# Mamba-2 layer: norms, split-precision projections, convolution, chunked scan, gating, residual

A Trainium2 kernel in Tile, and a series of changes to it. Each change is traced through the code, then its result is given.

The kernel runs one Mamba-2 layer over 512 tokens, and each fp32 operand of the large products is split into a high and a low F32R part whose three matmuls add up in PSUM. A first loop accumulates the B and C projections of group 0 while `x` is loaded, scaled, split and squared into `sx`. The main loop then walks the other 78 of the 80 entries of `seq` with 16 steps each, and `add` places the norm, the `dt` chain and the per-unit scan stages at chosen steps between the projection matmuls. Most scan tiles share one to three slots per tag, and a tile's first write waits until the earlier tile in its slot has had all its accesses. The last phase adds eight output blocks, scaled by `ry`, and the residual into `acc`, then applies the final norm.

## The inputs

The reference program's inputs, by name, type and shape:

~~~text
x: float32 [1, 512, 2048]
ln_g: float32 [1, 2048]
final_g: float32 [2048]
ssm_w_in: float32 [1, 2048, 10304]
ssm_conv_w: float32 [1, 4, 6144]
ssm_conv_b: float32 [1, 6144]
ssm_dt_bias: float32 [1, 64]
ssm_a_log: float32 [1, 64]
ssm_d: float32 [1, 64]
ssm_norm_g: float32 [1, 4096]
ssm_w_out: float32 [1, 4096, 2048]
pool_w_in: float32 [0, 2048, 8192]
pool_w_group: float32 [0, 4, 1024, 1024]
pool_scale: float32 [0, 4096]
pool_w_out: float32 [0, 4096, 2048]
~~~

## The kernel

This version passes the check below.

~~~python
from contextlib import ExitStack
import numpy as np
import concourse.bass as bass
import concourse.tile as tile
from concourse import mybir
from concourse._compat import with_exitstack
from concourse.masks import make_identity
F32 = mybir.dt.float32
F32R = mybir.dt.float32r
AF = mybir.ActivationFunctionType
ALU = mybir.AluOpType
MANUAL = {mybir.EngineType.PE, mybir.EngineType.SP}
P = 128
L = 512
DM = 2048
KT = DM // P
DI = 4096
G = 8
H = 64
HD = 64
NC = L // P
UPG = 4
NU = G * UPG
EPS = 1e-6
@with_exitstack
def mamba_layer(ctx: ExitStack, tc: tile.TileContext, d: dict, out: bass.AP):
    nc = tc.nc
    V, S, T, Q = nc.vector, nc.scalar, nc.tensor, nc.gpsimd
    sl = slice(None)
    ctx.enter_context(tc.manual_schedule(engines=MANUAL))
    const = ctx.enter_context(tc.tile_pool(name="const", bufs=1))
    wp = ctx.enter_context(tc.tile_pool(name="wp", bufs=3))
    yp0 = ctx.enter_context(tc.tile_pool(name="yp0", bufs=2))
    dram = ctx.enter_context(tc.tile_pool(name="dram", bufs=1, space=bass.MemoryType.DRAM))
    def psum(name, bufs):
        return tc.tile_pool(name=name, bufs=bufs, space=bass.MemoryType.PSUM)
    ps_mm = ctx.enter_context(psum("ps_mm", 2))
    ph1 = ExitStack()
    sp = ph1.enter_context(tc.tile_pool(name="ssd", bufs=1))
    phx = ExitStack()
    xp = phx.enter_context(tc.tile_pool(name="xhat", bufs=1, side="right"))
    ps_tr = ph1.enter_context(psum("ps_tr", 2))
    ps_yd = ph1.enter_context(psum("ps_yd", 1))
    ps_yo = ph1.enter_context(psum("ps_yo", 1))
    ps_st = ph1.enter_context(psum("ps_st", 1))
    lng = const.tile([P, KT], F32, name="lng")
    S.dma_start(lng, d["lng"])
    one = const.tile([P, 1], F32, name="one")
    V.memset(one, 1.0)
    S.activation(one, one, AF.Identity)
    par = const.tile([P, 48 * 5 + 2 * NU], F32, name="par")
    convw = par[:, 0:192].rearrange("p (t k) -> p t k", k=4)
    convb = par[:, 192:240]
    dskip = par[:, 240:240 + NU]
    ng = par[:, 240 + NU:240 + 2 * NU]
    dab = const.tile([P, 2 * H], F32, name="dab")
    dtb, expa = dab[:, 0:H], dab[:, H:2 * H]
    def load_piece(src, shape, parts=1):
        raw = wp.tile(shape, F32, name="raw", bufs=2)
        n = shape[1] // parts
        for i in range(parts):
            nc.sync.dma_start(raw[:, i * n:(i + 1) * n, :], src[:, i * n:(i + 1) * n, :])
        return raw
    def split_piece(raw, shape, parts=1):
        hi = wp.tile(shape, F32R, name="hi")
        lo = wp.tile(shape, F32R, name="lo")
        n = shape[1] // parts
        for i in range(parts):
            c = slice(i * n, (i + 1) * n)
            S.copy(out=hi[:, c, :], in_=raw[:, c, :])
            V.tensor_tensor(out=lo[:, c, :], in0=raw[:, c, :], in1=hi[:, c, :], op=ALU.subtract)
        return hi, lo
    def rsqrt_small(dst, ssq, pool, n, width, tag, bufs=1):
        v = pool.tile([P, width], F32, name=f"{tag}_v", bufs=bufs)
        V.tensor_scalar(out=v, in0=ssq, scalar1=1.0 / n, scalar2=EPS, op0=ALU.mult, op1=ALU.add)
        r = pool.tile([P, width], F32, name=f"{tag}_r", bufs=bufs)
        S.activation(r, v, AF.Sqrt)
        V.reciprocal(r, r)
        t = pool.tile([P, width], F32, name=f"{tag}_t", bufs=bufs)
        V.tensor_tensor(out=t, in0=r, in1=r, op=ALU.mult)
        V.tensor_tensor(out=t, in0=t, in1=v, op=ALU.mult)
        V.tensor_scalar(out=t, in0=t, scalar1=-0.5, scalar2=1.5, op0=ALU.mult, op1=ALU.add)
        V.tensor_tensor(out=dst, in0=r, in1=t, op=ALU.mult)
    yscr = [dram.tile([P, UPG, L], F32, name=f"yscr{g}") for g in range(G)]
    cscr = dram.tile([H, L], F32, name="cscr")
    escr = dram.tile([H, 2 * P], F32, name="escr")
    seq = [("B", 0), ("C", 0)]
    for u in range(NU):
        if u % UPG == UPG - 1 and u + 1 < NU:
            seq += [("B", (u + 1) // UPG), ("C", (u + 1) // UPG)]
        seq += [("x", u), ("z", u)]
    tile_of = {"z": 0, "x": 32, "B": 64, "C": 72}
    at = {s: i for i, s in enumerate(seq)}
    WSH = [P, 8, P]
    OSH = [P, 2, L]
    NP = 2 * len(seq)
    pieces = {}
    def w_src(n):
        kind, i = seq[n // 2]
        return d["wi"][tile_of[kind] + i, :, (n % 2) * 8:(n % 2) * 8 + 8, :]
    def get_piece(n):
        if n in pieces:
            return
        if n < NP:
            pieces[n] = split_piece(load_piece(w_src(n), WSH), WSH)
        else:
            kb, s, k2 = (n - NP) // 8, (n - NP) // 2 % 4, n % 2
            if kb < G - 1:
                pieces[n] = split_piece(load_piece(d["wo"][kb, s, :, 2 * k2:2 * k2 + 2, :], OSH), OSH)
    xh = [xp.tile([P, L], F32R, name=f"xh{k}") for k in range(KT)]
    xl = [xp.tile([P, L], F32R, name=f"xl{k}") for k in range(KT)]
    xr2 = [sp.tile([P, L + 3], F32, name=f"xr{i}") for i in range(2)]
    xbuf = [("csb", 2, 0), ("csb", 2, 0), ("m", 1, 0), ("msh", 1, 0), ("msl", 1, 0)]
    def load_x(k2):
        name, bufs, _ = xbuf[k2 % 5]
        raw = sp.tile([P, 2, L], F32, name=name, bufs=bufs)
        n = 2 if k2 else 1
        for j in range(0, 2, n):
            nc.sync.dma_start(raw[:, j:j + n, :], d["xT"][:, 2 * k2 + j:2 * k2 + j + n, :])
        return raw
    def split_x(k2, raw):
        for j in range(2):
            k = 2 * k2 + j
            S.activation(xh[k], raw[:, j, :], AF.Identity, scale=lng[:, k:k + 1])
            V.scalar_tensor_tensor(out=xl[k], in0=raw[:, j, :], scalar=lng[:, k:k + 1],
                                   in1=xh[k].bitcast(F32), op0=ALU.mult, op1=ALU.subtract)
    sx = const.tile([P, L], F32, name="sx")
    def square_x(k2, raw):
        S.activation(raw, raw, AF.Square)
        for j in range(2):
            if k2 + j == 0:
                V.tensor_copy(out=sx, in_=raw[:, 0, :])
            else:
                V.tensor_tensor(out=sx, in0=sx, in1=raw[:, j, :], op=ALU.add)
    def mm_k(ps, w, k8, k):
        hi, lo = w
        T.matmul(ps, hi[:, k8, :], xh[k], start=k == 0, stop=False)
        T.matmul(ps, hi[:, k8, :], xl[k], start=False, stop=False)
        T.matmul(ps, lo[:, k8, :], xh[k], start=False, stop=k == KT - 1)
    ps_bc = ps_yd.tile([P, 2, L], F32, name="yd")
    w0, raws, xraw = {}, {}, {}
    def bc_raw(t, half):
        raws[t, half] = wp.tile(WSH, F32, name="raw", bufs=2)
        w0[t, half] = (wp.tile(WSH, F32R, name="hi"), wp.tile(WSH, F32R, name="lo"))
    def bc_load(t, half, c):
        nc.sync.dma_start(raws[t, half][:, c, :], w_src(2 * t + half)[:, c, :])
    def bc_split(t, half, c):
        raw, (hi, lo) = raws[t, half], w0[t, half]
        S.copy(out=hi[:, c, :], in_=raw[:, c, :])
        V.tensor_tensor(out=lo[:, c, :], in0=raw[:, c, :], in1=hi[:, c, :], op=ALU.subtract)
    q0, q1 = slice(0, 4), slice(4, 8)
    for t in range(2):
        bc_raw(t, 0)
    bc_load(0, 0, q0)
    xraw[0] = load_x(0)
    bc_load(1, 0, q0)
    xraw[1] = load_x(1)
    bc_load(0, 0, q1)
    bc_load(1, 0, q1)
    xraw[2] = load_x(2)
    for k in range(KT):
        if k == 0:
            bc_split(0, 0, q0)
            split_x(0, xraw[0])
            bc_split(1, 0, q0)
        elif k % 2 == 0:
            split_x(k // 2, xraw[k // 2])
        if k % 2 == 0:
            square_x(k // 2, xraw.pop(k // 2))
        if k == 2:
            for t in range(2):
                bc_split(t, 0, q1)
            xraw[3] = load_x(3)
        if k == 4:
            for t in range(2):
                bc_raw(t, 1)
                bc_load(t, 1, sl)
                if t == 0:
                    xraw[4] = load_x(4)
            xraw[5] = load_x(5)
        if k == 6:
            for t in range(2):
                bc_split(t, 1, q0)
            xraw[6] = load_x(6)
            xraw[7] = load_x(7)
        if k == 8:
            for t in range(2):
                bc_split(t, 1, q1)
        if k == 10:
            nc.sync.dma_start(par, d["par"])
            get_piece(4)
            nc.sync.dma_start(dab, d["dab"].partition_broadcast(P))
        if k == 12:
            get_piece(5)
        for t in range(2):
            mm_k(ps_bc[:, t, :], w0[t, k // 8], k % 8, k)
    ident = const.tile([P, P], F32, name="ident")
    make_identity(nc, ident)
    mask = const.tile([P, 3, P], F32, name="mask")
    Q.memset(mask, 1.0)
    for i in (0, 2):
        Q.affine_select(out=mask[:, i, :], in_=mask[:, i, :], compare_op=ALU.is_ge, fill=0.0, base=0,
                        pattern=[[1, P]], channel_multiplier=-1)
    tri = mask[:, 0, :]
    ones = const.tile([P, P], F32, name="ones")
    Q.memset(ones, 1.0)
    for x in xr2:
        Q.memset(x[:, 0:3], 0.0)
    rtok = const.tile([P, NC], F32, name="rtok")
    rbc = const.tile([P, L], F32, name="rbc")
    def x_norm():
        pssq = ps_tr.tile([P, L], F32, name="tr")
        for c in range(NC):
            T.matmul(pssq[:, c:c + 1], sx[:, c * P:(c + 1) * P], ones[:, 0:1], start=True, stop=True)
        rsqrt_small(rtok, pssq[:, 0:NC], const, DM, NC, "rx")
        diag = sp.tile([P, NC, P], F32, name="xs", bufs=2)
        for c in range(NC):
            V.tensor_scalar(out=diag[:, c, :], in0=ident, scalar1=rtok[:, c:c + 1], scalar2=None, op0=ALU.mult)
        def rest():
            prb = ps_tr.tile([P, L], F32, name="tr")
            for c in range(NC):
                T.matmul(prb[:, c * P:(c + 1) * P], ones, diag[:, c, :], start=True, stop=True)
            V.tensor_copy(out=rbc, in_=prb)
        return rest
    dt = const.tile([P, NC, H], F32, name="dt")
    cs = const.tile([P, NC, H], F32, name="cs")
    wl = const.tile([P, NC, H], F32, name="wl")
    win = const.tile([P, 2, H], F32, name="win")
    dts = {}
    def dt_load():
        wd = load_piece(d["wdt"], [P, KT, HD])
        wa = [sp.tile([P, KT // 2, P], F32R, name=n) for n in ("msh", "msl")]
        for i in range(2):
            c = slice(i * 8, i * 8 + 8)
            S.copy(out=wa[i][:, :, 0:H], in_=wd[:, c, :])
            V.tensor_tensor(out=wa[i][:, :, H:P], in0=wd[:, c, :], in1=wa[i][:, :, 0:H], op=ALU.subtract)
        dts["w"] = wa
    def dt_mm():
        ps = ps_tr.tile([P, L], F32, name="tr")
        for k in range(KT):
            w = dts["w"][k // 8][:, k % 8, :]
            T.matmul(ps, w, xh[k], start=k == 0, stop=False)
            T.matmul(ps, w, xl[k], start=False, stop=k == KT - 1)
        dr = sp.tile([P, L], F32, name="xs", bufs=2)
        V.tensor_tensor(out=dr, in0=ps, in1=rbc, op=ALU.mult)
        dts["r"] = dr
    def dt_softplus():
        pt = ps_tr.tile([P, NC, P], F32, name="tr")
        for c in range(NC):
            T.transpose(pt[:, c, :], dts["r"][:, c * P:(c + 1) * P], ident)
        t0 = sp.tile([P, NC, H], F32, name="z", bufs=2)
        t1 = sp.tile([P, NC, H], F32, name="y", bufs=2)
        t2 = sp.tile([P, NC, H], F32, name="z", bufs=2)
        V.tensor_tensor(out=t0, in0=pt[:, :, 0:H], in1=dtb.unsqueeze(1).to_broadcast([P, NC, H]), op=ALU.add)
        V.tensor_tensor(out=t0, in0=pt[:, :, H:P], in1=t0, op=ALU.add)
        V.scalar_tensor_tensor(out=t1, in0=t0, scalar=-1.0, in1=t0, op0=ALU.mult, op1=ALU.max)
        S.activation(t1, t1, AF.Exp, scale=-1.0)
        V.tensor_scalar(out=t2, in0=t1, scalar1=2.0, scalar2=None, op0=ALU.add)
        V.reciprocal(t2, t2)
        V.tensor_tensor(out=t1, in0=t1, in1=t2, op=ALU.mult)
        V.tensor_tensor(out=t2, in0=t1, in1=t1, op=ALU.mult)
        q = sp.tile([P, NC, H], F32, name="y", bufs=2)
        V.tensor_scalar(out=q, in0=t2, scalar1=1.0 / 17, scalar2=None, op0=ALU.mult)
        for n in (15, 13, 11, 9, 7, 5, 3):
            V.scalar_tensor_tensor(out=q, in0=q, scalar=1.0 / n, in1=t2, op0=ALU.add, op1=ALU.mult)
        V.scalar_tensor_tensor(out=q, in0=q, scalar=1.0, in1=t1, op0=ALU.add, op1=ALU.mult)
        V.tensor_scalar(out=t0, in0=t0, scalar1=0.0, scalar2=None, op0=ALU.max)
        V.scalar_tensor_tensor(out=dt, in0=q, scalar=2.0, in1=t0, op0=ALU.mult, op1=ALU.add)
        S.activation(expa, expa, AF.Exp)
        V.scalar_tensor_tensor(out=t1, in0=dt, scalar=-1.0, in1=expa.unsqueeze(1).to_broadcast([P, NC, H]),
                               op0=ALU.mult, op1=ALU.mult)
        dts["a"] = t1
    def dt_sums():
        pc = ps_tr.tile([P, NC, H], F32, name="tr")
        T.matmul(pc, tri, dts["a"], start=True, stop=True)
        V.tensor_copy(out=cs, in_=pc)
        pl = ps_tr.tile([P, NC, H], F32, name="tr")
        T.matmul(pl, ones, dts["a"], start=True, stop=True)
        V.tensor_tensor(out=wl, in0=pl, in1=cs, op=ALU.subtract)
        V.tensor_tensor(out=win[:, 0, :], in0=pl[:, 1, :], in1=wl[:, 0, :], op=ALU.add)
        V.tensor_copy(out=win[:, 1, :], in_=wl[:, 1, :])
        S.activation(win, win, AF.Exp)
    def dt_spread():
        pct = ps_tr.tile([H, NC, P], F32, name="tr")
        for c in range(NC):
            T.transpose(pct[:, c, :], cs[:, c, :], ident)
        cst = sp.tile([H, NC, P], F32, name="z", bufs=2)
        V.tensor_copy(out=cst, in_=pct)
        nc.sync.dma_start(cscr, cst.rearrange("h c l -> h (c l)"))
        ec = sp.tile([H, 2, P], F32, name="y", bufs=2)
        S.activation(ec[:, 0, :], cst[:, 2, :], AF.Exp)
        S.activation(ec[:, 1, :], cst[:, 3, :], AF.Exp, bias=cst[:, 2, P - 1:P])
        nc.sync.dma_start(escr, ec.rearrange("h c l -> h (c l)"))
    nconv = [0]
    def conv_silu(ps, t, name, bufs):
        xr = xr2[nconv[0] % 2]
        nconv[0] += 1
        V.tensor_tensor(out=xr[:, 3:L + 3], in0=ps, in1=rbc, op=ALU.mult)
        ca = sp.tile([P, L], F32, name=name, bufs=bufs)
        V.tensor_scalar(out=ca, in0=xr[:, 3:L + 3], scalar1=convw[:, t, 3:4], scalar2=convb[:, t:t + 1],
                        op0=ALU.mult, op1=ALU.add)
        for k in range(3):
            V.scalar_tensor_tensor(out=ca, in0=xr[:, k:k + L], scalar=convw[:, t, k:k + 1], in1=ca,
                                   op0=ALU.mult, op1=ALU.add)
        S.activation(ca, ca, AF.Silu)
        return ca
    def split(src, shape, name, bufs=1):
        hi = sp.tile(shape, F32R, name=name + "h", bufs=bufs)
        lo = sp.tile(shape, F32R, name=name + "l", bufs=bufs)
        S.copy(out=hi, in_=src)
        V.tensor_tensor(out=lo, in0=src, in1=hi, op=ALU.subtract)
        return hi, lo
    def mm3(o, a, b, sa, sb):
        T.matmul(o, a[0][sa], b[0][sb], start=True, stop=False)
        T.matmul(o, a[0][sa], b[1][sb], start=False, stop=False)
        T.matmul(o, a[1][sa], b[0][sb], start=False, stop=True)
    gr = [dict() for _ in range(G)]
    un = [dict() for _ in range(NU)]
    def g_b(g, ps):
        gr[g]["Bs"] = conv_silu(ps, 32 + g, "bc", 2)
        gr[g]["B"] = split(gr[g]["Bs"], [P, L], "bs")
    def g_bt(g):
        pbt = ps_tr.tile([P, 2, P], F32, name="tr")
        for c in range(2):
            T.transpose(pbt[:, c, :], gr[g]["Bs"][:, c * P:(c + 1) * P], ident)
        gr[g]["Bt"] = split(pbt, [P, 2, P], "bt", 2)
    def g_c(g, ps):
        gr[g]["C"] = split(conv_silu(ps, 40 + g, "bc", 2), [P, L], "cst", 2)
    def g_cb(g):
        cbm = sp.tile([P, 2, 3, P], F32, name="cbm")
        for i in range(2):
            pcb = ps_tr.tile([P, 3, P], F32, name="tr")
            s0 = slice(i * 2 * P, i * 2 * P + P)
            s1 = slice(i * 2 * P + P, (i + 1) * 2 * P)
            l2 = slice(i * 2 * P, (i + 1) * 2 * P)
            mm3(pcb[:, 0:2, :], gr[g]["B"], gr[g]["C"], (sl, s0), (sl, l2))
            mm3(pcb[:, 2, :], gr[g]["B"], gr[g]["C"], (sl, s1), (sl, s1))
            V.tensor_tensor(out=cbm[:, i], in0=pcb, in1=mask, op=ALU.mult)
        gr[g]["cbm"] = cbm
    def u_load(u):
        csb = sp.tile([P, 2, L], F32, name="csb", bufs=2)
        nc.sync.dma_start(csb, cscr[2 * u:2 * u + 2, :].partition_broadcast(P))
        ecs = sp.tile([P, 2 * P], F32, name="ecs", bufs=3)
        for hh in range(2):
            nc.sync.dma_start(ecs[hh * HD:hh * HD + HD, :], escr[2 * u + hh, :].partition_broadcast(HD))
        un[u]["csb"], un[u]["ecs"] = csb, ecs
    def u_decay(u):
        csb, h0, cbm = un[u]["csb"], 2 * u, gr[u // UPG]["cbm"]
        m = sp.tile([P, 2, 6 * P], F32, name="m")
        ma = m[:, :, 0:4 * P].rearrange("p c (h l) -> p c h l", h=2)
        mb = m[:, :, 4 * P:6 * P].rearrange("p c (h l) -> p c h l", h=2)
        for i in range(2):
            for hh in range(2):
                h = h0 + hh
                la = csb[:, hh, i * 2 * P:i * 2 * P + P]
                lb = csb[:, hh, i * 2 * P + P:(i + 1) * 2 * P]
                V.tensor_scalar(out=ma[:, i, hh, 0:P], in0=la, scalar1=cs[:, 2 * i, h:h + 1], scalar2=0.0,
                                op0=ALU.subtract, op1=ALU.min)
                V.tensor_scalar(out=ma[:, i, hh, P:2 * P], in0=lb, scalar1=wl[:, 2 * i, h:h + 1], scalar2=0.0,
                                op0=ALU.add, op1=ALU.min)
                V.tensor_scalar(out=mb[:, i, hh, :], in0=lb, scalar1=cs[:, 2 * i + 1, h:h + 1], scalar2=0.0,
                                op0=ALU.subtract, op1=ALU.min)
        S.activation(m, m, AF.Exp)
        for i in range(2):
            V.tensor_tensor(out=ma[:, i], in0=ma[:, i], op=ALU.mult,
                            in1=cbm[:, i, 0:2, :].rearrange("p b l -> p (b l)").unsqueeze(1).to_broadcast([P, 2, 2 * P]))
            V.tensor_tensor(out=mb[:, i], in0=mb[:, i], op=ALU.mult,
                            in1=cbm[:, i, 2, :].unsqueeze(1).to_broadcast([P, 2, P]))
        un[u]["ms"] = split(m, [P, 2, 6 * P], "ms")
    def u_x(u, ps):
        un[u]["xs"] = conv_silu(ps, u, "xs", 2)
    def u_xt(u):
        xs, h0 = un[u]["xs"], 2 * u
        pt = ps_tr.tile([P, NC, 2, HD], F32, name="tr")
        for c in range(NC):
            T.transpose(pt[:, c], xs[:, c * P:(c + 1) * P], ident)
        xd = sp.tile([P, NC, 2, HD], F32, name="xd")
        V.tensor_tensor(out=xd, in0=pt, in1=dt[:, :, h0:h0 + 2].unsqueeze(3).to_broadcast([P, NC, 2, HD]),
                        op=ALU.mult)
        xw = sp.tile([P, 2, 2, HD], F32, name="xw")
        V.tensor_tensor(out=xw, in0=xd[:, 0:2],
                        in1=win[:, :, h0:h0 + 2].unsqueeze(3).to_broadcast([P, 2, 2, HD]), op=ALU.mult)
        un[u]["xws"] = split(xw, [P, 2, 2, HD], "xws")
        un[u]["xdt"] = split(xd, [P, NC, 2, HD], "xdt")
    def u_state(u):
        pst = ps_st.tile([P, 2 * HD], F32, name="st")
        Bt, xw = gr[u // UPG]["Bt"], un[u]["xws"]
        terms = [(Bt[0], xw[0]), (Bt[0], xw[1]), (Bt[1], xw[0])]
        for c in range(2):
            for i, (a, b) in enumerate(terms):
                T.matmul(pst, a[:, c, :], b[:, c].rearrange("p h d -> p (h d)"), start=c + i == 0, stop=c + i == 3)
        un[u]["sts"] = split(pst, [P, 2 * HD], "sts")
    def u_yd(u, i):
        if i == 0:
            un[u]["pyd"] = ps_yd.tile([P, 2, 2, 2 * P], F32, name="yd")
        pyd, xs = un[u]["pyd"], un[u]["xs"]
        x, m = un[u]["xdt"], un[u]["ms"]
        terms = [(x[0], m[0]), (x[0], m[1]), (x[1], m[0])]
        for j, (a, b) in enumerate(terms):
            T.matmul(pyd[:, i].rearrange("p h l -> p (h l)"), a[:, 2 * i].rearrange("p h d -> p (h d)"),
                     b[:, i, 0:4 * P], start=j == 0, stop=False)
        for j, (a, b) in enumerate(terms):
            T.matmul(pyd[:, i, :, P:2 * P], a[:, 2 * i + 1].rearrange("p h d -> p (h d)"),
                     b[:, i, 4 * P:6 * P].rearrange("p (h l) -> p h l", h=2), start=False, stop=j == 2)
        if i == 1:
            y = sp.tile([P, L], F32, name="y", bufs=2)
            for hh in range(2):
                r = slice(hh * HD, hh * HD + HD)
                V.scalar_tensor_tensor(out=y[r].rearrange("p (c l) -> p c l", c=2),
                                       in0=xs[r].rearrange("p (c l) -> p c l", c=2),
                                       scalar=dskip[r, u:u + 1], in1=pyd[r, :, hh, :],
                                       op0=ALU.mult, op1=ALU.add)
            un[u]["y"] = y
    def u_z(u, ps):
        z = sp.tile([P, L], F32, name="z", bufs=2)
        V.tensor_tensor(out=z, in0=ps, in1=rbc, op=ALU.mult)
        S.activation(z, z, AF.Silu)
        un[u]["z"] = z
    def u_yo(u):
        y, ecs = un[u]["y"], un[u]["ecs"]
        pyo = ps_yo.tile([P, 2 * P], F32, name="yo")
        mm3(pyo, un[u]["sts"], gr[u // UPG]["C"], (sl,), (sl, slice(2 * P, L)))
        V.tensor_tensor(out=ecs, in0=pyo, in1=ecs, op=ALU.mult)
        V.tensor_tensor(out=y[:, 2 * P:L], in0=y[:, 2 * P:L], in1=ecs, op=ALU.add)
        V.tensor_tensor(out=y, in0=y, in1=un[u]["z"], op=ALU.mult)
        nc.sync.dma_start(yscr[u // UPG][:, u % UPG, :], y)
        sq = sp.tile([P, L], F32, name="z", bufs=2)
        if u == 0:
            S.activation(sx, y, AF.Square)
        else:
            S.activation(sq, y, AF.Square)
            V.tensor_tensor(out=sx, in0=sx, in1=sq, op=ALU.add)
    ev = {}
    def add(step, f, *a):
        ev.setdefault(step, []).append((f, a))
    for g in range(G):
        b = at["B", g] * KT
        if g:
            add(b + 25, g_bt, g)
            add(b + 52, g_cb, g)
    for u in range(NU):
        b = at["x", u] * KT
        if u > 1:
            add(b - 14, u_load, u)
            add(b + (5 if u > 2 else 14), u_decay, u)
            add(b + 25, u_xt, u)
            add(b + 33, u_state, u)
            add(b + 34, u_yd, u, 0)
            add(b + 36, u_yd, u, 1)
            add(b + 42, u_yo, u)
        elif u == 1:
            add(b + 13, u_load, u)
            add(b + 25, u_xt, u)
            add(b + 31, u_decay, u)
            add(b + 33, u_state, u)
            add(b + 44, u_yd, u, 0)
            add(b + 45, u_yd, u, 1)
            add(b + 48, u_yo, u)
        else:
            add(b + 45, u_xt, u)
            add(b + 52, u_decay, u)
            add(b + 53, u_state, u)
            add(b + 61, u_yd, u, 0)
            add(b + 62, u_yd, u, 1)
            add(b + 66, u_yo, u)
    def run(step):
        for f, a in ev.pop(step, ()):
            f(*a)
    def finish(n, ps):
        kind, i = seq[n]
        {"B": g_b, "C": g_c, "x": u_x, "z": u_z}[kind](i, ps)
    def load_y(kb, pool):
        yh, yl = [], []
        for k2 in range(2):
            yr = pool.tile([P, 2, L], F32, name="yr", bufs=1)
            nc.sync.dma_start(yr, yscr[kb][:, 2 * k2:2 * k2 + 2, :])
            h = pool.tile([P, 2, L], F32R, name="yh", bufs=2)
            lo = pool.tile([P, 2, L], F32R, name="yl", bufs=2)
            for j in range(2):
                kk = kb * 4 + k2 * 2 + j
                S.activation(h[:, j, :], yr[:, j, :], AF.Identity, scale=ng[:, kk:kk + 1])
                V.scalar_tensor_tensor(out=lo[:, j, :], in0=yr[:, j, :], scalar=ng[:, kk:kk + 1],
                                       in1=h[:, j, :].bitcast(F32), op0=ALU.mult, op1=ALU.subtract)
                yh.append(h[:, j, :])
                yl.append(lo[:, j, :])
        return yh, yl
    ys = {}
    def first_y():
        ys[0] = load_y(0, yp0)
    add(len(seq) * KT - 60, first_y)
    b0 = 2 * KT
    st = {}
    def norm_a():
        st["rest"] = x_norm()
    def norm_b():
        st["rest"]()
        finish(0, ps_bc[:, 0, :])
        finish(1, ps_bc[:, 1, :])
    add(b0 + 3, dt_load)
    add(b0 + 5, norm_a)
    add(b0 + 14, norm_b)
    add(b0 + 16, dt_mm)
    add(b0 + 17, g_bt, 0)
    add(b0 + 20, dt_softplus)
    add(b0 + 24, g_cb, 0)
    add(b0 + 42, dt_sums)
    add(b0 + 44, dt_spread)
    add(b0 + 44, u_load, 0)
    for n in range(2, len(seq)):
        ps = None
        for k in range(KT):
            if k % 8 == 0:
                get_piece(2 * n + k // 8 + 2)
            run(n * KT + k)
            if ps is None:
                ps = ps_mm.tile([P, L], F32, name="mm")
            mm_k(ps, pieces[2 * n + k // 8], k % 8, k)
            if k % 8 == 7:
                del pieces[2 * n + k // 8]
        finish(n, ps)
    phx.close()
    op = ctx.enter_context(tc.tile_pool(name="op", bufs=1, side="right"))
    acc = [op.tile([P, DM], F32, name=f"acc{t}") for t in range(NC)]
    step = len(seq) * KT
    def mm_o(ps, y, w, t):
        tt = slice(t * P, (t + 1) * P)
        for k in range(4):
            hi, lo = w[k // 2]
            hi, lo = hi[:, k % 2, :], lo[:, k % 2, :]
            T.matmul(ps, y[0][k][:, tt], hi, start=k == 0, stop=False)
            T.matmul(ps, y[0][k][:, tt], lo, start=False, stop=False)
            T.matmul(ps, y[1][k][:, tt], hi, start=False, stop=k == 3)
    def y_norm():
        pssq = ps_tr.tile([P, L], F32, name="tr")
        for c in range(NC):
            T.matmul(pssq[:, c:c + 1], sx[:, c * P:(c + 1) * P], ones[:, 0:1], start=True, stop=True)
        rsqrt_small(ry, pssq[:, 0:NC], const, DI, NC, "ry")
    ry = const.tile([P, NC], F32, name="ry")
    ps_o = ps_mm
    add(max(ev) + 8, y_norm)
    wlast = []
    def last_piece(i):
        s, k2 = i // 2, i % 2
        raw = load_piece(d["wo"][G - 1, s, :, 2 * k2:2 * k2 + 2, :], OSH)
        hi = fp.tile(OSH, F32R, name=f"hi{i}")
        lo = fp.tile(OSH, F32R, name=f"lo{i}")
        S.copy(out=hi, in_=raw)
        V.tensor_tensor(out=lo, in0=raw, in1=hi, op=ALU.subtract)
        wlast.append((hi, lo))
    for kb in range(G - 1):
        for s in range(4):
            n0 = NP + (kb * 4 + s) * 2
            for t in range(NC):
                if t % 2 == 0:
                    get_piece(n0 + 2 + t // 2)
                if kb > 2 and s % 2 and t == 1:
                    last_piece(2 * (kb - 3) + s // 2)
                if s == 1 and t == 0:
                    ys[kb + 1] = load_y(kb + 1, yp0 if kb % 2 else op)
                for k in range(4):
                    run(step)
                    step += 1
                c = slice(s * L, (s + 1) * L)
                a = acc[t][:, c]
                if kb == 1:
                    xt = fp.tile([P, L], F32, name="xt", bufs=3)
                    nc.sync.dma_start(xt, d["x"][t * P:(t + 1) * P, c])
                    V.scalar_tensor_tensor(out=a, in0=a, scalar=ry[:, t:t + 1], in1=xt, op0=ALU.mult, op1=ALU.add)
                ps = ps_o.tile([P, L], F32, name="mm")
                mm_o(ps, ys[kb], (pieces[n0], pieces[n0 + 1]), t)
                if kb == 0:
                    S.copy(out=a, in_=ps)
                else:
                    V.scalar_tensor_tensor(out=a, in0=ps, scalar=ry[:, t:t + 1], in1=a, op0=ALU.mult, op1=ALU.add)
            del pieces[n0], pieces[n0 + 1]
        if kb == 0:
            assert not ev
            ph1.close()
            ps_o = ctx.enter_context(psum("ps_o", 6))
            fp = ctx.enter_context(tc.tile_pool(name="fp", bufs=1))
            fg = fp.tile([P, DM], F32, name="fg")
            nc.sync.dma_start(fg, d["fg"].partition_broadcast(P))
    kb = G - 1
    for t in range(NC):
        ss = fp.tile([P, 4], F32, name="ss", bufs=2)
        xg = op.tile([P, DM], F32, name="xg")
        for s in range(4):
            ps = ps_o.tile([P, L], F32, name="mm")
            mm_o(ps, ys[kb], wlast[2 * s:2 * s + 2], t)
            a = acc[t][:, s * L:(s + 1) * L]
            V.scalar_tensor_tensor(out=a, in0=ps, scalar=ry[:, t:t + 1], in1=a, op0=ALU.mult, op1=ALU.add)
            sq = fp.tile([P, L], F32, name="sq", bufs=2)
            S.activation(sq, a, AF.Square, accum_out=ss[:, s:s + 1])
            V.tensor_tensor(out=xg[:, s * L:(s + 1) * L], in0=a, in1=fg[:, s * L:(s + 1) * L], op=ALU.mult)
        s1 = fp.tile([P, 1], F32, name="s1", bufs=2)
        V.tensor_reduce(out=s1, in_=ss, axis=mybir.AxisListType.X, op=ALU.add)
        ro = fp.tile([P, 1], F32, name="ro", bufs=2)
        rsqrt_small(ro, s1, fp, DM, 1, "ro", 2)
        for i in range(2):
            c = slice(i * (DM // 2), (i + 1) * (DM // 2))
            if i == 0:
                V.tensor_scalar(out=xg[:, c], in0=xg[:, c], scalar1=ro, scalar2=None, op0=ALU.mult)
            else:
                S.activation(xg[:, c], xg[:, c], AF.Identity, scale=ro)
            (nc.sync, nc.scalar)[i].dma_start(out[t * P:(t + 1) * P, c], xg[:, c])
def layout(x, ln_g, final_g, w_in, conv_w, conv_b, dt_bias, a_log, dsk, norm_g, w_out):
    c = np.ascontiguousarray
    w = w_in[0]
    return {
        "x": c(x[0]),
        "xT": c(x[0].T.reshape(KT, P, L).transpose(1, 0, 2)),
        "lng": c(ln_g[0].reshape(KT, P).T),
        "fg": c(final_g),
        "wi": c(w[:, :10240].reshape(KT, P, 80, P).transpose(2, 1, 0, 3)),
        "wdt": c(w[:, 10240:].reshape(KT, P, H).transpose(1, 0, 2)),
        "par": c(np.concatenate([conv_w[0].reshape(4, 48, P).transpose(2, 1, 0).reshape(P, 192),
                                 conv_b[0].reshape(48, P).T, np.repeat(dsk[0], HD).reshape(NU, P).T,
                                 norm_g[0].reshape(NU, P).T], axis=1)),
        "dab": c(np.concatenate([dt_bias[0], a_log[0]])),
        "wo": c(w_out[0].reshape(G, 4, P, 4, L).transpose(0, 3, 2, 1, 4)),
    }
def kernel(x, ln_g, final_g, ssm_w_in, ssm_conv_w, ssm_conv_b, ssm_dt_bias, ssm_a_log, ssm_d,
           ssm_norm_g, ssm_w_out, **unused):
    import concourse.bacc as bacc
    from concourse.bass_utils import run_bass_kernel_spmd
    arrays = layout(*[np.asarray(a) for a in (x, ln_g, final_g, ssm_w_in, ssm_conv_w, ssm_conv_b,
                                              ssm_dt_bias, ssm_a_log, ssm_d, ssm_norm_g, ssm_w_out)])
    nc = bacc.Bacc("TRN2", target_bir_lowering=False, num_devices=1)
    d = {n: nc.dram_tensor(f"in_{n}", a.shape, mybir.dt.from_np(a.dtype), kind="ExternalInput").ap()
         for n, a in arrays.items()}
    out = nc.dram_tensor("out", (L, DM), F32, kind="ExternalOutput").ap()
    with tile.TileContext(nc) as tc:
        mamba_layer(tc, d, out)
    r = run_bass_kernel_spmd(nc, [{f"in_{n}": a for n, a in arrays.items()}], core_ids=[0])
    return r.results[0]["out"].reshape(1, L, DM)
~~~

## The check

Each version is built for the chip and then run in the instruction-level simulator with its race detector on. The run must end, and the outputs must be finite and agree with the reference within bounds. A version can fail by a data race (a PSUM bank conflict among them), a semaphore race, a deadlock, NaN or inf, wrong values, a read of memory that it has not written, or a refusal by the build. The simulator fills memory that was never written with NaN and refuses most reads of bytes that still belong to an earlier tile. Tile gives a tile its slot at its first write; tiles of one tag take their slots in the order in which the code first writes them, while other ready work may be reordered; a deadlock over slots is found when the kernel is built.

## Change 1, to the kernel above

~~~diff
--- before.py
+++ after.py
@@ -213,7 +213,7 @@
         for c in range(NC):
             T.matmul(pssq[:, c:c + 1], sx[:, c * P:(c + 1) * P], ones[:, 0:1], start=True, stop=True)
         rsqrt_small(rtok, pssq[:, 0:NC], const, DM, NC, "rx")
-        diag = sp.tile([P, NC, P], F32, name="xs", bufs=2)
+        diag = sp.tile([P, NC, P], F32, name="z", bufs=2)
         for c in range(NC):
             V.tensor_scalar(out=diag[:, c, :], in0=ident, scalar1=rtok[:, c:c + 1], scalar2=None, op0=ALU.mult)
         def rest():
@@ -241,7 +241,7 @@
             w = dts["w"][k // 8][:, k % 8, :]
             T.matmul(ps, w, xh[k], start=k == 0, stop=False)
             T.matmul(ps, w, xl[k], start=False, stop=k == KT - 1)
-        dr = sp.tile([P, L], F32, name="xs", bufs=2)
+        dr = sp.tile([P, L], F32, name="y", bufs=2)
         V.tensor_tensor(out=dr, in0=ps, in1=rbc, op=ALU.mult)
         dts["r"] = dr
     def dt_softplus():
~~~

The change gives `diag` in `x_norm` the tag `z` and `dr` in `dt_mm` the tag `y`, where both had `xs`. Two things are to be checked: whether the `prb` matmuls finish reading `diag` before a later `z` tile takes its slot, and whether `dr` can leave its `y` slot for `q` while `t1` stays live until `dt_sums`.

`diag` is the first `z` tile, written in `norm_a` at `b0 + 5`, and the four `prb` matmuls of `norm_b` at `b0 + 14` read it. The tag has two slots, so `t0` takes the free one and `t2` needs the slot of `diag`. `prb` is copied into `rbc`, `dr` is `ps` times `rbc`, the transposes of `dr` fill `pt`, and `t0`, `t1` and `t2` are computed from `pt` in that order. The first write of `t2` therefore lies downstream of all four reads of `diag`.

The `y` tiles are first written in the order `dr`, `t1`, `q`, `ec`. Four transposes in `dt_softplus` read `dr`, and the first two writes of `t0` read all four blocks of `pt`. Those reads are over before `t1`, then `t2`, then `q` exist, so `q` gets the slot of `dr`. `t1` keeps the other slot until the `tri` and `ones` matmuls at `b0 + 42`. `ec` at `b0 + 44` takes the slot that `q` leaves once `dt` is written. Every wait points at earlier work.

Verdict: it passes the check.

Result: the version passed the check.

## Change 2, to the kernel above

~~~diff
--- before.py
+++ after.py
@@ -284,7 +284,7 @@
         pct = ps_tr.tile([H, NC, P], F32, name="tr")
         for c in range(NC):
             T.transpose(pct[:, c, :], cs[:, c, :], ident)
-        cst = sp.tile([H, NC, P], F32, name="z", bufs=2)
+        cst = sp.tile([H, NC, P], F32, name="xd")
         V.tensor_copy(out=cst, in_=pct)
         nc.sync.dma_start(cscr, cst.rearrange("h c l -> h (c l)"))
         ec = sp.tile([H, 2, P], F32, name="y", bufs=2)
@@ -424,7 +424,7 @@
         V.tensor_tensor(out=y[:, 2 * P:L], in0=y[:, 2 * P:L], in1=ecs, op=ALU.add)
         V.tensor_tensor(out=y, in0=y, in1=un[u]["z"], op=ALU.mult)
         nc.sync.dma_start(yscr[u // UPG][:, u % UPG, :], y)
-        sq = sp.tile([P, L], F32, name="z", bufs=2)
+        sq = un[u]["z"]
         if u == 0:
             S.activation(sx, y, AF.Square)
         else:
~~~

The change puts `cst` under the single-slot tag `xd` and lets `u_yo` write its squares into `un[u]["z"]` instead of a new `z` tile. Two things are to be checked: whether every read of `cst`, the `cscr` DMA included, ends before `u_xt` writes its `xd`, and whether `un[u]["z"]` has had its last read when `Square` overwrites it.

`cst` holds 4 × 128 fp32 values per partition, 2048 bytes, as does `xd`. Its readers are the DMA into `cscr` and the two `Exp` activations into `ec`, all in `dt_spread` at `b0 + 44`. `u_xt` of unit 0 stands at `b0 + 45`, and with one `xd` slot its first write waits for the release of `cst`, which depends on all three readers, the DMA's completion included. The DMA needs only `cst`, and `ec` needs the `y` slot that `q` left when `dt` was written. None of them needs `xd`, so the wait ends.

`z` is read by `V.tensor_tensor(out=y, in0=y, in1=un[u]["z"], op=ALU.mult)`. `Square` reads the `y` which that line writes, so it starts after the read of `z`. The add into `sx` then reads the squares and ends the tile's life. Unit 0 squares straight into `sx`. `u_yo` of unit `u` stands at most 66 steps after its `b`, while `z` of unit `u + 2` follows step `b + 95`, so two slots suffice.

Verdict: it passes the check.

Result: the version passed the check.

## Change 3, to the kernel above

~~~diff
--- before.py
+++ after.py
@@ -125,13 +125,20 @@
             V.scalar_tensor_tensor(out=xl[k], in0=raw[:, j, :], scalar=lng[:, k:k + 1],
                                    in1=xh[k].bitcast(F32), op0=ALU.mult, op1=ALU.subtract)
     sx = const.tile([P, L], F32, name="sx")
+    sqs = []
+    sqbuf = [(n, 2) for n in ("xs", "bc", "y", "z", "csth", "cstl") for _ in range(2)] + \
+        [(n, 1) for n in ("xd", "xdth", "xdtl", "bsh")]
     def square_x(k2, raw):
-        S.activation(raw, raw, AF.Square)
         for j in range(2):
-            if k2 + j == 0:
-                V.tensor_copy(out=sx, in_=raw[:, 0, :])
-            else:
-                V.tensor_tensor(out=sx, in0=sx, in1=raw[:, j, :], op=ALU.add)
+            name, bufs = sqbuf[2 * k2 + j]
+            sq = sp.tile([P, L], F32, name=name, bufs=bufs)
+            S.activation(sq, raw[:, j, :], AF.Square)
+            sqs.append(sq)
+    def add_x(k):
+        if k == 0:
+            V.tensor_tensor(out=sx, in0=sqs[0], in1=sqs[1], op=ALU.add)
+        elif k > 1:
+            V.tensor_tensor(out=sx, in0=sx, in1=sqs[k], op=ALU.add)
     def mm_k(ps, w, k8, k):
         hi, lo = w
         T.matmul(ps, hi[:, k8, :], xh[k], start=k == 0, stop=False)
@@ -141,7 +148,8 @@
     w0, raws, xraw = {}, {}, {}
     def bc_raw(t, half):
         raws[t, half] = wp.tile(WSH, F32, name="raw", bufs=2)
-        w0[t, half] = (wp.tile(WSH, F32R, name="hi"), wp.tile(WSH, F32R, name="lo"))
+        pool, a, b = (yp0, "yh", "yl") if t and half else (wp, "hi", "lo")
+        w0[t, half] = (pool.tile(WSH, F32R, name=a), pool.tile(WSH, F32R, name=b))
     def bc_load(t, half, c):
         nc.sync.dma_start(raws[t, half][:, c, :], w_src(2 * t + half)[:, c, :])
     def bc_split(t, half, c):
~~~

The change makes `square_x` write squares into tiles under later `sp` tags, defines `add_x` for the sums, and places one split weight half in `yp0`. Two things are to be checked: whether `sx` holds the sum of all sixteen squares when `x_norm` reads it, and whether the weight tiles under `yh` and `yl` are released before `load_y` needs those slots.

`square_x` now writes sixteen tiles and appends them to `sqs`; its two lines with `out=sx` are gone, and the sums now stand in `add_x`. The first loop still calls `square_x(k // 2, xraw.pop(k // 2))`, and the event list goes on with `add(b0 + 3, dt_load)` and `add(b0 + 5, norm_a)`; `add_x` appears as a definition alone. At step 32 + 5 = 37, `x_norm` runs four `pssq` matmuls that read `sx[:, c * P:(c + 1) * P]`, all 512 columns. The first writer of `sx` that runs is `S.activation(sx, y, AF.Square)` in `u_yo` of unit 0, at step 32 + 66 = 98.

That write cannot move ahead of the matmuls: `y` depends on `rbc`, `rbc` on `rtok`, and `rtok` on `pssq` itself. The matmuls therefore read `sx` before anything has been stored there.

The `yh` and `yl` tiles hold 8 × 128 fp32 values, 4096 bytes, the size of `load_y`'s tiles. Their matmuls end with the first loop, and `first_y` comes at step 1280 − 60 = 1220, so that place is sound.

Verdict: it reads memory that it has not written, or goes out of bounds.

Result: the version read memory that it had not written, or went out of bounds.

~~~text
RuntimeError: Attempt to read data for sbuf tensor sx_140 (id: 44) accessed memory that's uninitialized
~~~

## Change 4, to the kernel above

~~~diff
--- before.py
+++ after.py
@@ -442,7 +442,7 @@
         b = at["x", u] * KT
         if u > 1:
             add(b - 14, u_load, u)
-            add(b + (5 if u > 2 else 14), u_decay, u)
+            add(b + 5, u_decay, u)
             add(b + 25, u_xt, u)
             add(b + 33, u_state, u)
             add(b + 34, u_yd, u, 0)
~~~

The change schedules `u_decay` for unit 2 at `b + 5`, as for later units, instead of `b + 14`. Two things are to be checked: whether unit 1's `u_yd` matmuls can finish with `msh` and `msl` while unit 2's split waits for those single slots, and whether `csb`, `cs`, `wl` and `cbm` hold unit 2's inputs when the earlier `u_decay` reads them.

Unit 2 has `b` = 96, so its `u_decay` now stands at step 101, while unit 1's `u_yd` calls stand at 64 + 44 = 108 and 109. `msh` and `msl` have one slot each, so unit 2's split waits for the matmuls at 108 and 109. Those matmuls need `xdt` of unit 1 from step 89, `ms` of unit 1 from step 95, and the `yd` slot that unit 0's `y` frees after step 94. The projection matmuls up to step 109 use weight pieces 12 and 13, fetched at steps 80 and 88. All of this precedes step 101 in the code, so nothing the matmuls wait for stands behind the split, and the slots come free.

`csb` of unit 2 is loaded by `u_load` at step 82, and the read of the tile waits for that DMA. `cs` and `wl` are written in `dt_sums` at step 74. `cbm` of group 0 comes from step 56, and group 1 replaces it at 128 + 52 = 180. `m` is free once unit 1's split has read it. At step 101 every input is unit 2's own.

Verdict: it passes the check.

Result: the version passed the check.

## Change 5, to the kernel above

~~~diff
--- before.py
+++ after.py
@@ -457,7 +457,7 @@
             add(b + 45, u_yd, u, 1)
             add(b + 48, u_yo, u)
         else:
-            add(b + 45, u_xt, u)
+            add(b + 34, u_xt, u)
             add(b + 52, u_decay, u)
             add(b + 53, u_state, u)
             add(b + 61, u_yd, u, 0)
@@ -583,7 +583,6 @@
     kb = G - 1
     for t in range(NC):
         ss = fp.tile([P, 4], F32, name="ss", bufs=2)
-        xg = op.tile([P, DM], F32, name="xg")
         for s in range(4):
             ps = ps_o.tile([P, L], F32, name="mm")
             mm_o(ps, ys[kb], wlast[2 * s:2 * s + 2], t)
@@ -591,7 +590,7 @@
             V.scalar_tensor_tensor(out=a, in0=ps, scalar=ry[:, t:t + 1], in1=a, op0=ALU.mult, op1=ALU.add)
             sq = fp.tile([P, L], F32, name="sq", bufs=2)
             S.activation(sq, a, AF.Square, accum_out=ss[:, s:s + 1])
-            V.tensor_tensor(out=xg[:, s * L:(s + 1) * L], in0=a, in1=fg[:, s * L:(s + 1) * L], op=ALU.mult)
+            V.tensor_tensor(out=a, in0=a, in1=fg[:, s * L:(s + 1) * L], op=ALU.mult)
         s1 = fp.tile([P, 1], F32, name="s1", bufs=2)
         V.tensor_reduce(out=s1, in_=ss, axis=mybir.AxisListType.X, op=ALU.add)
         ro = fp.tile([P, 1], F32, name="ro", bufs=2)
@@ -599,10 +598,10 @@
         for i in range(2):
             c = slice(i * (DM // 2), (i + 1) * (DM // 2))
             if i == 0:
-                V.tensor_scalar(out=xg[:, c], in0=xg[:, c], scalar1=ro, scalar2=None, op0=ALU.mult)
+                V.tensor_scalar(out=acc[t][:, c], in0=acc[t][:, c], scalar1=ro, scalar2=None, op0=ALU.mult)
             else:
-                S.activation(xg[:, c], xg[:, c], AF.Identity, scale=ro)
-            (nc.sync, nc.scalar)[i].dma_start(out[t * P:(t + 1) * P, c], xg[:, c])
+                S.activation(acc[t][:, c], acc[t][:, c], AF.Identity, scale=ro)
+            nc.sync.dma_start(out[t * P:(t + 1) * P, c], acc[t][:, c])
 def layout(x, ln_g, final_g, w_in, conv_w, conv_b, dt_bias, a_log, dsk, norm_g, w_out):
     c = np.ascontiguousarray
     w = w_in[0]
~~~

The change moves `u_xt` of unit 0 from `b + 45` to `b + 34`, drops `xg` so the final scaling works in place in `acc[t]`, and issues both output DMAs from `nc.sync`. Two things are to be checked: whether `Square` reads each slice of `acc[t]` before the `fg` multiply overwrites it, and whether `dt` and `win` are written before unit 0's `u_xt` reads them.

In each pass over `s`, `S.activation(sq, a, AF.Square, accum_out=ss[:, s:s + 1])` is written ahead of `V.tensor_tensor(out=a, in0=a, ...)` with `fg`. The second line overwrites what the first one reads, so it is ordered behind it across the two engines. The four slices of 512 columns are disjoint, and the scaling by `ro` follows `ss`. The in-place form keeps the sums right.

`at["x", 0]` is 2, so `b` and `b0` are both 32. `dt_softplus` writes `dt` at step 52. `u_xt` of unit 0 now runs at 32 + 34 = 66 and reads `dt` for `xd`, which is in order. It then computes `xw` with `in1=win[:, :, h0:h0 + 2]`. `win` gets its first values in `dt_sums`, at `b0 + 42` = step 74.

Dependencies follow the order in which the code issues accesses. The read at step 66 has no earlier write to wait for, and the writes at step 74 are instead held behind that read. `xw` is computed from a `win` that holds nothing yet.

Verdict: it reads memory that it has not written, or goes out of bounds.

Result: the version read memory that it had not written, or went out of bounds.

~~~text
RuntimeError: Attempt to read data for sbuf tensor win_377 (id: 79) accessed memory that's uninitialized
~~~

## Change 6, on top of change 2

~~~diff
--- before.py
+++ after.py
@@ -125,13 +125,20 @@
             V.scalar_tensor_tensor(out=xl[k], in0=raw[:, j, :], scalar=lng[:, k:k + 1],
                                    in1=xh[k].bitcast(F32), op0=ALU.mult, op1=ALU.subtract)
     sx = const.tile([P, L], F32, name="sx")
+    sqs = []
+    sqbuf = [(n, 2) for n in ("xs", "bc", "y", "z", "csth", "cstl") for _ in range(2)] + \
+        [(n, 1) for n in ("xd", "xdth", "xdtl", "bsh")]
     def square_x(k2, raw):
-        S.activation(raw, raw, AF.Square)
         for j in range(2):
-            if k2 + j == 0:
-                V.tensor_copy(out=sx, in_=raw[:, 0, :])
-            else:
-                V.tensor_tensor(out=sx, in0=sx, in1=raw[:, j, :], op=ALU.add)
+            name, bufs = sqbuf[2 * k2 + j]
+            sq = sp.tile([P, L], F32, name=name, bufs=bufs)
+            S.activation(sq, raw[:, j, :], AF.Square)
+            sqs.append(sq)
+    def add_x(k):
+        if k == 0:
+            V.tensor_tensor(out=sx, in0=sqs[0], in1=sqs[1], op=ALU.add)
+        elif k > 1:
+            V.tensor_tensor(out=sx, in0=sx, in1=sqs[k], op=ALU.add)
     def mm_k(ps, w, k8, k):
         hi, lo = w
         T.matmul(ps, hi[:, k8, :], xh[k], start=k == 0, stop=False)
@@ -213,7 +220,7 @@
         for c in range(NC):
             T.matmul(pssq[:, c:c + 1], sx[:, c * P:(c + 1) * P], ones[:, 0:1], start=True, stop=True)
         rsqrt_small(rtok, pssq[:, 0:NC], const, DM, NC, "rx")
-        diag = sp.tile([P, NC, P], F32, name="xs", bufs=2)
+        diag = sp.tile([P, NC, P], F32, name="z", bufs=2)
         for c in range(NC):
             V.tensor_scalar(out=diag[:, c, :], in0=ident, scalar1=rtok[:, c:c + 1], scalar2=None, op0=ALU.mult)
         def rest():
@@ -241,7 +248,7 @@
             w = dts["w"][k // 8][:, k % 8, :]
             T.matmul(ps, w, xh[k], start=k == 0, stop=False)
             T.matmul(ps, w, xl[k], start=False, stop=k == KT - 1)
-        dr = sp.tile([P, L], F32, name="xs", bufs=2)
+        dr = sp.tile([P, L], F32, name="y", bufs=2)
         V.tensor_tensor(out=dr, in0=ps, in1=rbc, op=ALU.mult)
         dts["r"] = dr
     def dt_softplus():
@@ -436,33 +443,15 @@
     for g in range(G):
         b = at["B", g] * KT
         if g:
-            add(b + 25, g_bt, g)
+            add(b + (25 if g > 1 else 30), g_bt, g)
             add(b + 52, g_cb, g)
     for u in range(NU):
         b = at["x", u] * KT
-        if u > 1:
-            add(b - 14, u_load, u)
-            add(b + (5 if u > 2 else 14), u_decay, u)
-            add(b + 25, u_xt, u)
-            add(b + 33, u_state, u)
-            add(b + 34, u_yd, u, 0)
-            add(b + 36, u_yd, u, 1)
-            add(b + 42, u_yo, u)
-        elif u == 1:
-            add(b + 13, u_load, u)
-            add(b + 25, u_xt, u)
-            add(b + 31, u_decay, u)
-            add(b + 33, u_state, u)
-            add(b + 44, u_yd, u, 0)
-            add(b + 45, u_yd, u, 1)
-            add(b + 48, u_yo, u)
-        else:
-            add(b + 45, u_xt, u)
-            add(b + 52, u_decay, u)
-            add(b + 53, u_state, u)
-            add(b + 61, u_yd, u, 0)
-            add(b + 62, u_yd, u, 1)
-            add(b + 66, u_yo, u)
+        w = [-14, 7, 27, 34, 36, 37, 43]
+        if u < 4:
+            w = [[57, 62, 54, 70, 78, 79, 82], [26, 50, 36, 50, 74, 75, 78], [2, 44, 40, 50, 62, 63, 66], [-14, 7, 29, 37, 39, 40, 46]][u]
+        for o, f in zip(w, (u_load, u_decay, u_xt, u_state, lambda u: u_yd(u, 0), lambda u: u_yd(u, 1), u_yo)):
+            add(b + o, f, u)
     def run(step):
         for f, a in ev.pop(step, ()):
             f(*a)
@@ -487,7 +476,7 @@
     ys = {}
     def first_y():
         ys[0] = load_y(0, yp0)
-    add(len(seq) * KT - 60, first_y)
+    add(len(seq) * KT - 56, first_y)
     b0 = 2 * KT
     st = {}
     def norm_a():
@@ -496,16 +485,18 @@
         st["rest"]()
         finish(0, ps_bc[:, 0, :])
         finish(1, ps_bc[:, 1, :])
+        finish(2, st["x0"])
+    for k in range(KT):
+        add(b0 + k // 2, add_x, k)
     add(b0 + 3, dt_load)
-    add(b0 + 5, norm_a)
-    add(b0 + 14, norm_b)
+    add(b0 + 10, norm_a)
+    add(b0 + 16, norm_b)
     add(b0 + 16, dt_mm)
-    add(b0 + 17, g_bt, 0)
-    add(b0 + 20, dt_softplus)
-    add(b0 + 24, g_cb, 0)
-    add(b0 + 42, dt_sums)
-    add(b0 + 44, dt_spread)
-    add(b0 + 44, u_load, 0)
+    add(b0 + 30, g_bt, 0)
+    add(b0 + 26, dt_softplus)
+    add(b0 + 37, g_cb, 0)
+    add(b0 + 53, dt_sums)
+    add(b0 + 56, dt_spread)
     for n in range(2, len(seq)):
         ps = None
         for k in range(KT):
@@ -517,7 +508,10 @@
             mm_k(ps, pieces[2 * n + k // 8], k % 8, k)
             if k % 8 == 7:
                 del pieces[2 * n + k // 8]
-        finish(n, ps)
+        if n == 2:
+            st["x0"] = ps
+        else:
+            finish(n, ps)
     phx.close()
     op = ctx.enter_context(tc.tile_pool(name="op", bufs=1, side="right"))
     acc = [op.tile([P, DM], F32, name=f"acc{t}") for t in range(NC)]
@@ -562,7 +556,7 @@
                     step += 1
                 c = slice(s * L, (s + 1) * L)
                 a = acc[t][:, c]
-                if kb == 1:
+                if kb == 1 + t:
                     xt = fp.tile([P, L], F32, name="xt", bufs=3)
                     nc.sync.dma_start(xt, d["x"][t * P:(t + 1) * P, c])
                     V.scalar_tensor_tensor(out=a, in0=a, scalar=ry[:, t:t + 1], in1=xt, op0=ALU.mult, op1=ALU.add)
@@ -583,7 +577,7 @@
     kb = G - 1
     for t in range(NC):
         ss = fp.tile([P, 4], F32, name="ss", bufs=2)
-        xg = op.tile([P, DM], F32, name="xg")
+        xg = acc[t - 1] if t else fp.tile([P, DM], F32, name="xg")
         for s in range(4):
             ps = ps_o.tile([P, L], F32, name="mm")
             mm_o(ps, ys[kb], wlast[2 * s:2 * s + 2], t)
@@ -596,13 +590,14 @@
         V.tensor_reduce(out=s1, in_=ss, axis=mybir.AxisListType.X, op=ALU.add)
         ro = fp.tile([P, 1], F32, name="ro", bufs=2)
         rsqrt_small(ro, s1, fp, DM, 1, "ro", 2)
-        for i in range(2):
-            c = slice(i * (DM // 2), (i + 1) * (DM // 2))
-            if i == 0:
+        n = 2 if t < NC - 1 else 4
+        for i in range(n):
+            c = slice(i * (DM // n), (i + 1) * (DM // n))
+            if i < n - 1:
                 V.tensor_scalar(out=xg[:, c], in0=xg[:, c], scalar1=ro, scalar2=None, op0=ALU.mult)
             else:
                 S.activation(xg[:, c], xg[:, c], AF.Identity, scale=ro)
-            (nc.sync, nc.scalar)[i].dma_start(out[t * P:(t + 1) * P, c], xg[:, c])
+            (nc.sync, nc.scalar)[i // (n - 1)].dma_start(out[t * P:(t + 1) * P, c], xg[:, c])
 def layout(x, ln_g, final_g, w_in, conv_w, conv_b, dt_bias, a_log, dsk, norm_g, w_out):
     c = np.ascontiguousarray
     w = w_in[0]
~~~

The change defers the `sx` sums to `add_x`, reschedules the early units, spreads the residual add over `kb == 1 + t`, and reuses `acc[t - 1]` as `xg`. Two things are to be checked: whether `sx` is complete before `norm_a` and each `sqs` slot free for its tag's next tile, and whether every block's product in `acc[t]` is multiplied by `ry` exactly once.

`add_x` runs at `b0 + k // 2`, so its last two calls fall at `b0 + 7`. The call for `k` = 0 adds `sqs[0]` and `sqs[1]`, and those for 2 to 15 add the rest, which makes sixteen squares ahead of `norm_a` at `b0 + 10`. The next tiles of these tags start with `diag` at `b0 + 10`, then `dr` and the convolution tiles at `b0 + 16`, when every `sqs` tile has been read. `sx` and the slots hold.

`S.copy(out=a, in_=ps)` stores block 0 unscaled, and from `kb` = 1 on every block is added as `ps` times `ry`. The line `in0=a, scalar=ry[:, t:t + 1], in1=xt` now runs at `kb == 1 + t`. Call block `kb`'s product p`kb`. For `t` = 1, `a` is p0, then p0 + p1·ry; at `kb` = 2 it becomes p0·ry + p1·ry² + x. Block 1 is scaled twice. For `t` = 2 this hits blocks 1 and 2, for `t` = 3 blocks 1 to 3; `t` = 0 alone is right. Rows 128 to 511 come out finite and wrong.

Verdict: it gives wrong values.

Result: the version gave wrong values.

~~~text
output 0 (1, 512, 2048): relative error 1.805e-01 (under 2e-2 is asked for); farthest at (0, 167, 983): 1.0027341842651367 for -0.5234033465385437
~~~
